# A change to a kernel

A Trainium2 kernel in raw Bass. Each change is traced through the code before it is run; then its result is given, and at the end why.

## The inputs

From the reference program:

~~~python
D_MODEL = 1024
BATCH = 1
SEQ = 256
DEPTH = 4
N_MIXERS = 3
HEAD_DIM = 64
N_HEADS = 12
MIX_WIDTH = N_HEADS * HEAD_DIM
N_MEM = 256
N_MEM_HEADS = 4
MEM_WIDTH = N_MEM_HEADS * HEAD_DIM
ROPE_DIM = HEAD_DIM // 4
ROPE_THETA = 500000.0
POS_OFFSET_RANGE = 8192
IDX_HEADS = 8
IDX_DIM = 64
TOPK_MAX = 256
QBLOCK_A = 64
DIL_PAIRS = ((128, 1), (512, 4), (2048, 16))
B_GROUP_HEADS = 4
B_V_DIM = MIX_WIDTH // B_GROUP_HEADS
MOBA_BLOCK = 256
MOBA_TOPK = 3
QBLOCK_C = 16
D_FF = -(-8 * D_MODEL // (3 * 256)) * 256
ALPHA = (2 * DEPTH) ** 0.25
BETA = (8 * DEPTH) ** -0.25
LN_EPS = 1e-5
WIDTH_A = 3 * MIX_WIDTH + IDX_HEADS * IDX_DIM + IDX_HEADS + IDX_DIM + MEM_WIDTH
WIDTH_BC = 3 * MIX_WIDTH + MEM_WIDTH
DEPTH_2 = 2
PLE_DIM = 256
DA_HEADS = 4
DA_V = 2 * HEAD_DIM
DA_QK = DA_HEADS * 2 * HEAD_DIM
DA_WIDTH = DA_HEADS * DA_V
MLA_HEADS = 8
MLA_NOPE = 64
MLA_ROPE = 32
MLA_V = 64
MLA_Q_RANK = 256
MLA_KV_RANK = 128
MLA_WIDTH = MLA_HEADS * MLA_V
SW_HEADS = 8
SW_KV_HEADS = 2
def setup_inputs(seed=0):
    out = dict(first_inputs(seed))
    for name, value in second_inputs(seed + 1).items():
        if name != "x":
            out[name + "_2"] = value
    return out
def setup_inputs(seed=0):
    import zlib
    import numpy as np
    out = dict(_drawn_inputs(seed))
    spreads = {}
    factors = {'mem_ln_g': 8.0,
     'idx_kn_g': 5.959,
     'idx_kn_b': 6.708,
     'mla_q_norm_2': 5.75,
     'mla_kv_norm_2': 2.772,
     'sw_sinks_2': 5.228}
    for name, (base, spread) in spreads.items():
        noise = np.random.default_rng([zlib.crc32(name.encode()), seed]).standard_normal(out[name].shape)
        drawn = base * np.exp(spread * noise) if base else spread * noise
        out[name] = __import__('jax').numpy.asarray(drawn.astype(out[name].dtype))
    for name, factor in factors.items():
        out[name] = (out[name] * factor).astype(out[name].dtype)
    return out
~~~

## The kernel

This version passes the check below. Parts that the changes do not touch are left out, as marked.

~~~python
import math
from contextlib import ExitStack
import numpy as np
import concourse.bass as bass
from concourse import mybir
F32 = mybir.dt.float32
F32R = mybir.dt.float32r
I32 = mybir.dt.int32
ALU = mybir.AluOpType
ACT = mybir.ActivationFunctionType
AX = mybir.AxisListType
P = 128
T = 2
N = T * P
D = 1024
DEPTH = 4
HD = 64
# ... lines 18 to 20 left out
IDXH = 8
# ... lines 22 to 28 left out
MLA_K = 96
BIAS_HEADS = DA_H + SW_H
REL_BUCKETS = 32
# ... lines 32 to 35 left out
CAUSAL = 384
# ... lines 37 to 49 left out
def t5_bucket_rows():
# ... lines 51 to 53 left out
    half = REL_BUCKETS // 2
# ... lines 55 to 62 left out
def shape_constants():
# ... lines 64 to 66 left out
        both = np.concatenate([keep(q0, k0), keep(q1, k1)], 1)
        return np.where(both, 0.0, NEG).astype(np.float32)
    masks = np.stack([
# ... lines 70 to 87 left out
class Phase:
    def __init__(self, kind, layer=None, chunks=None, t_need=0, batches=None, steps=None, block=None,
                 stage_need=0, bias_need=0, fn=None, n=None, incs=1, act_taken=0, dve_taken=0,
                 act_need=0, src=None, dst=None, low=None, z=None, gain=None, head=None,
                 heads=None, first=0, steps_before=0, index_before=0):
        self.kind = kind
        self.layer = layer
        self.chunks = chunks
        self.t_need = t_need
        self.batches = batches
        self.steps = steps
        self.block = block
        self.stage_need = stage_need
        self.bias_need = bias_need
        self.fn = fn
        self.n = n
        self.incs = incs
        self.act_taken = act_taken
        self.dve_taken = dve_taken
        self.act_need = act_need
        self.src = src
        self.dst = dst
        self.low = low
        self.z = z
        self.gain = gain
        self.head = head
        self.heads = heads
        self.first = first
        self.steps_before = steps_before
        self.index_before = index_before
class Batch:
    def __init__(self, b, moves, dst, split, after, hi=0):
        self.b = b
        self.moves = moves
        self.dst = dst
        self.split = split
        self.after = after
        self.hi = hi
class Chunk:
    def __init__(self, c, index, acts, k_tiles, col, width, how, dst, eng, count, act_taken,
                 dve_taken_before, stage_before, bank, free_when):
        self.c = c
        self.index = index
        self.acts = acts
        self.k_tiles = k_tiles
        self.col = col
        self.width = width
        self.how = how
        self.dst = dst
        self.eng = eng
        self.count = count
        self.act_taken = act_taken
        self.dve_taken_before = dve_taken_before
        self.stage_before = stage_before
        self.bank = bank
        self.free_when = free_when
        self.units = []
        self.last = None
class Unit:
    def __init__(self, u, k0, nk, chunk, weight):
        self.u = u
        self.k0 = k0
        self.nk = nk
        self.chunk = chunk
        self.weight = weight
        self.pre = []
        self.gain = None
# ... lines 155 to 160 stand in the diff
        self.q = q
        self.k = k
        self.v = v
        self.out = out
        self.width = width
        self.dv = dv
        self.scale = scale
        self.flavour = flavour
        self.mask = mask
        self.heads_out = heads_out
        self.pre = pre
        self.v_taken = v_taken
        self.bias_row = bias_row
        self.maps = len(q)
        self.s = 0
        self.i = 0
        self.bank = 0
        self.free_when = []
        self.before = []
        self.fill = []
        self.tb = []
        self.mixed = 0
        self.normal = 0
        self.pool_normal = 0
        self.ahead = []
class Turn:
    def __init__(self, b, j, blocks):
# ... lines 188 to 193 stand in the diff
        self.g = g
        self.b = b
        self.stage = None
class Plan:
    def __init__(self):
        self.phases = []
        self.units = []
        self.chunks = []
        self.n_t = 0
        self.n_hi = 0
        self.n_steps = 0
        self.n_stage = 0
        self.n_taken = {"dve": 0, "act": 0}
        self.n_index = 0
        self.n_mixed = 0
        self.n_normal = 0
        self.n_pool_normal = 0
        self.n_bias = 0
        self.block = 1
        self.k_ready = {"x": [0] * 8, "h": [0] * (FF // P), "s": [0] * 4, "s2": [0] * 4,
                        "mixed": [0] * 8}
        self.out_ready = [0] * 8
        self.bank_held = [None] * 4
        self.pair = 1
        self.fixed_pair = None
    def take_banks(self, bank, n, then):
        waits = []
        for b in range(bank, bank + n):
            if self.bank_held[b] is not None and self.bank_held[b] not in waits:
                waits.append(self.bank_held[b])
            self.bank_held[b] = then
        return waits
    def add(self, kind, **kw):
        ph = Phase(kind, **kw)
        self.phases.append(ph)
        return ph
    def batch(self, source, moves, dst, split, after):
        b = Batch(self.n_t, moves, dst, split, after)
        self.n_t += 1
# ... lines 233 to 236 left out
    def split_batches(self, source, k0, nk, dst, d0, after):
        out = []
        for k in range(0, nk, 4):
            m = min(4, nk - k)
            for t in range(T) if m > 2 else (None,):
# ... lines 242 to 244 left out
                out.append(self.batch(source, moves, (dst, d0 + k, m, P, t), True, when))
            for j in range(m):
                self.k_ready[dst][d0 + k + j] = self.n_t
                if dst == "s" and d0 + k + j >= 2:
                    self.k_ready["s2"][d0 + k + j - 2] = self.n_t
        return out
    def half_batches(self, source, half, dst, after):
        k = 4 * half
        out = [self.batch(source, [(source, t, (k + j) * P, P) for j in range(4)], (dst, k, 4, P, t), True, after[t])
               for t in range(T)]
        self.k_ready[dst][k:k + 4] = [self.n_t] * 4
        return out
    def head_batches(self, source, cols, width, dst, d0, after):
# ... lines 258 to 263 left out
    def open_chunk(self, weight, k_tiles, acts, spec, index, before=None):
        col, width, how, dst = spec
# ... lines 266 to 270 left out
        bank = 2 * self.pair
# ... lines 272 to 286 left out
    def linear(self, weight, k_tiles, acts, chunks, before=None, gains=None):
        ph = self.add("linear", chunks=[])
        for ci, spec in enumerate(chunks):
            ch = self.open_chunk(weight, k_tiles, acts, spec, ci, before)
            ph.chunks.append(ch)
            if ci == 0:
                ch.units[0].gain = gains
        return ph
# ... lines 295 to 300 left out
    def attention(self, steps, layer=None, fill=(), fill_steps=1):
        ph = self.add("attention", t_need=self.n_t, steps=steps, layer=layer, block=self.block, first=self.n_steps,
                      index_before=self.n_index, bias_need=self.n_bias, stage_need=self.n_stage)
# ... lines 304 to 308 left out
        def scores_of(i):
            s = steps[i]
            s.s, s.i = self.n_steps, i
            self.n_steps += 1
            if s.pre is not None:
                s.before = s.pre()
# ... lines 315 to 324 left out
        for i, s in enumerate(steps):
            ahead = 1 if s.maps > 2 or fill and i < fill_steps else 2
            while scored <= min(i + ahead, len(steps) - 1):
                s.ahead.append(scores_of(scored))
                scored += 1
            self.fixed_pair = fill_pair
            while len(s.fill) < per_step and (waiting or opened):
                if not opened:
                    weight, k_tiles, acts, spec = waiting.pop(0)
                    opened += self.open_chunk(weight, k_tiles, acts, spec, 0).units
                s.fill.append(opened.pop(0))
# ... lines 336 to 339 left out
            if self.block == 1:
# ... lines 341 to 345 left out
                for _, tile, _, _ in s.out:
                    self.out_ready[tile] = s.s + 1
            for j in range(1 if s.flavour in ("dilated", "differential") else s.maps):
                s.tb.append(Turn(self.n_t, j, 3 if s.width == CAUSAL else 4))
                self.n_t += 1
        assert not waiting and not opened
        return ph
def plan(w):
# ... lines 354 to 357 left out
    def norm(gain, fn, source, rest="norm_rest", between=None):
# ... lines 359 to 363 left out
        ph = p.stage(rest, gain=gain, incs=2)
        gain.stage = ph.n
        p_gains.append(gain)
        after = norm_src()
# ... lines 368 to 371 left out
        return ("stage", p.n_stage)
    def norm_src():
        return [("stage", p.n_stage - 1), ("stage", p.n_stage)]
    def taken(n=None):
# ... lines 376 to 382 stand in the diff
    p.linear(w["w_mem_kv"][0], 8, "x", [(0, 512, "mem_kv", 0)], second)
    p.add("tables")
    for l in range(1, DEPTH):
        p.linear(w["w_mem_kv"][l], 8, "x", [(0, 512, "mem_kv", l)])
# ... lines 387 to 391 left out
    for l in range(DEPTH):
        kind, j = l % 3, l // 3
        width = 3144 if kind == 0 else 2560
        qm = 2888 if kind == 0 else 2304
        win = (w["w_in_a"], w["w_in_b"], w["w_in_c"])[kind][j]
        src = ("U", width, 0)
        v_a = (2 * MIX, 512)
        load = dict(layer=l, steps_before=p.n_steps)
        if kind == 0:
            lin_copy(win, src, [(2304, 292), (2596, 292)], before=second)
            p.stage("rope_index", src=src, layer=j)
            lin_copy(win, src, [(0, 512)])
            p.add("load_mem_kv", **load)
# ... lines 405 to 414 stand in the diff
            fill = [(win, 8, "x", (2048, 256, "copy", (src, 2048))), (win, 8, "x", (qm, 256, "copy", (src, qm)))]
        else:
            lin_copy(win, src, [(0, 512), (512, 512), (1024, 512)], before=second)
            p.add("load_mem_kv", **load)
            p.stage("rope_heads", src=src)
            lin_copy(win, src, [v_a])
            fill = [(win, 8, "x", (2048, 512, "copy", (src, 2048)))]
            if kind == 1:
                lin_copy(win, src, [(2048, 512)])
# ... lines 424 to 427 left out
        p.transpose(p.head_batches(src, [P * i for i in range(6)], P, "QT", 0, roped)
                    + p.head_batches(src, [MIX + P * i for i in range(6)], P, "KT", 0, roped))
        def memory_tiles(l=l, src=src, qm=qm, v_all=v_all):
            return (p.head_batches(src, [qm, qm + P], P, "QT", 6, ("acc_taken_dve", v_all))
                    + p.head_batches("MKV", [0, P], P, "KT", 6, ("mem_kv_landed", 16 * (l + 1))))
        def pair(i, src, col, tile, **kw):
            return Step(q=[(i, HD * m, HD) for m in range(2)], k=[(i, HD * m, HD) for m in range(2)],
                        v=[(src, col + HD * m, HD, m, 0, HD * m) for m in range(2)], out=[(0, tile, 0, P)], **kw)
        if kind == 1:
            def dilated(b):
                whole, part = 3 * (b // 2) + 2 * (b % 2), 3 * (b // 2) + 1
                at = HD * (b % 2)
                return Step(q=[(2 * g + b // 2, at, HD) for g in range(3)],
                            k=[(2 * g + b // 2, at, HD) for g in range(3)],
                            v=[(src, 2 * MIX + P * whole, P, 0, 0, 0), (src, 2 * MIX + P * part + at, HD, 0, 1, at)],
                            out=[(0, whole, 0, P), (1, part, at, at + HD)], flavour="dilated", v_taken=v_now)
            steps = [dilated(b) for b in range(4)]
        else:
            steps = [pair(i, src, 2 * MIX + P * i, i, mask="selected" if kind == 0 else "causal",
# ... lines 447 to 451 left out
        p.linear(w["w_out"][l], 8, "mixed", [(c, n, "residual", c) for c, n in column_chunks(0, D)], gains=g)
        second = norm(g, "layer_norm", "x")
        chunks, before = [], dict(second)
# ... lines 455 to 461 left out
        for i, (c, n) in enumerate(widths):
            chunks += [(c, n, "silu", ("G",)), (FF + c, n, "up", i)]
            if i:
                before[(2 * i + 1, 0)] = h_batches(i - 1)
        p.linear(w["w_gate_up"][l], 8, "x", chunks, before)
        g = ln_gain("ln2_g", "ln2_b", l)
        k_last = widths[-1][0] // P
        p.linear(w["w_down"][l], FF // P, "h", [(c, n, "residual", c) for c, n in column_chunks(0, D)],
# ... lines 470 to 475 left out
    for l in range(DEPTH_2):
        win = w["w_in_2"][l]
        g = ln_gain("norm_pre_2", None, l)
        p.units[-1].late_gain = g
# ... lines 480 to 482 left out
        def branch(weight, mixed, first, between=()):
# ... lines 484 to 491 left out
        lin_copy(win, da, [(0, 512), (512, 512), (1024, 512)], before=second)
# ... lines 493 to 546 left out
def build(nc, a, out):
# ... lines 548 to 551 left out
    with ExitStack() as ctx:
        def sb(name, shape, dt=F32):
            return ctx.enter_context(nc.sbuf_tensor(name, shape, dt))
        def sem(name):
            return ctx.enter_context(nc.semaphore(name))
# ... lines 557 to 576 left out
        sums = sb("sums", [P, 2, 4])
# ... lines 578 to 580 left out
        with att:
            def sba(name, shape, dt=F32):
                return att.enter_context(nc.sbuf_tensor(name, shape, dt))
            U = sba("U", [P, 7488])
            QT = sba("QT", [P, 8, N])
            KT = sba("KT", [P, 8, N])
            L = sba("L", [P, 2 * 3 * CAUSAL])
# ... lines 588 to 594 left out
        ctx.enter_context(nc.sbuf_tensor("attention_or_ffn", [P, 7488 + 4096 + 6 * CAUSAL + 1024], F32))
        first = ExitStack()
        with first:
            masks = first.enter_context(nc.sbuf_tensor("masks", [P, 4, CAUSAL], F32))
            selected = first.enter_context(nc.sbuf_tensor("selected", [P, CAUSAL], F32))
            scores = first.enter_context(nc.sbuf_tensor("scores", [P, CAUSAL], F32))
# ... lines 601 to 606 left out
        ctx.enter_context(nc.sbuf_tensor("first_or_second", [P, 4 * CAUSAL + 2 * CAUSAL + T * 512 + T * P], F32))
# ... lines 608 to 611 left out
        ops = ctx.enter_context(nc.psum_tensor("ops", [P, 2, 512], F32))
        S = {n: sem(n) for n in (
            "ident_landed", "prologue_landed", "x_landed", "mem_landed", "lambda_terms", "lambda_exp", "angles",
            "trig_done", "rel_ready", "rel_rows_made", "rel_rows_saved", "mem_kv_saved",
            "mem_kv_landed", "bias_landed", "ple_landed", "out_landed", "hi_ready", "lo_ready",
            "unit_used", "acc_taken_dve", "acc_taken_act", "t_ready", "t_hi", "t_taken", "stage",
            "scores_ready", "logits_ready", "max_ready", "probs_ready", "mixed_ready", "pv_ready",
# ... lines 619 to 623 left out
        def rows(src):
            if src == "x":
                return x[:]
            if src == "tmp":
                return tmp[:].rearrange("p (t c) -> p t c", t=T)
            if src == "H":
                return H[:]
            if src == "Y":
                return gain[:, :, 1, :]
            if src == "KI":
                return KI[:].rearrange("p (t c) -> p t c", t=T)
            if src == "MKV":
                return MKV[:].rearrange("p (t c) -> p t c", t=T)
            name, cols, off = src
            buf = {"U": U, "tmp": tmp}[name]
            if name == "tmp":
                off = 0
            return buf[:, off:off + T * cols].rearrange("p (t c) -> p t c", t=T)
# ... lines 642 to 649 left out
        def batch_dst(b, buf):
            _, d0, m, width, t = b.dst
# ... lines 652 to 654 left out
        def batch_src(b):
            _, _, m, width, t = b.dst
# ... lines 657 to 685 left out
        def _(sp):
# ... lines 687 to 697 left out
            sp.dma_start(rows("tmp"), a["mem"][0].rearrange("(t p) d -> p t d", p=P)).then_inc(S["mem_landed"], 16)
# ... lines 699 to 716 left out
        def _(pool):
# ... lines 718 to 738 left out
            for ph in p.phases:
                if ph.kind == "linear":
                    for ch in ph.chunks:
                        for u in ch.units:
                            split_unit(u.u + AHEAD)
                elif ph.kind == "attention":
# ... lines 745 to 750 left out
        def _(act):
            def split_unit(n):
                if n >= len(p.units):
                    return
                u = p.units[n]
# ... lines 756 to 758 left out
                nc.scalar.copy(w_hi[:, n % SPLIT, 0:u.nk, 0:u.chunk.width],
                               raw[:, n % RAW, 0:u.nk, 0:u.chunk.width]).then_inc(S["hi_ready"], 1)
            def batch_hi(b):
                act.wait_ge(S["t_ready"], b.b + 1)
                hi, _, _ = act_split(b.dst[0])
                nc.scalar.copy(batch_dst(b, hi), batch_src(b)).then_inc(S["t_hi"], 1)
# ... lines 765 to 776 left out
            def take_chunk(ch):
                act.wait_ge(S["unit_used"], ch.last + 1)
                act.wait_ge(S["stage"], ch.stage_before)
                if ch.how == "silu":
                    fn = ACT.Silu
                    if ch.dst[0] == "G":
                        dst = G[:, :, 0:ch.width]
                        if ch.index:
                            act.wait_ge(S["acc_taken_dve"], ch.dve_taken_before)
                    else:
                        src, col = ch.dst
                        dst = rows(src)[:, :, col:col + ch.width]
                else:
                    fn = ACT.Sigmoid
                    _, _, col = ch.dst
                    dst = rows("tmp")[:, :, col:col + ch.width]
                    act.wait_ge(S["acc_taken_dve"], ch.dve_taken_before)
                nc.scalar.activation(dst, acc[:, ch.bank:ch.bank + 2, 0:ch.width], fn).then_inc(S["acc_taken_act"], 1)
            def after_unit(u):
# ... lines 796 to 801 stand in the diff
                if s.flavour == "sinks":
                    nc.scalar.activation(sink_exp[:, slot, :], sink_exp[:, slot, :], ACT.Exp)
                for m in range(1 if s.flavour == "dilated" else s.maps):
                    for t in range(T):
                        part = lg[:, :, tile_cols(s, t)] if s.flavour == "dilated" else lg[:, m, tile_cols(s, t)]
# ... lines 807 to 817 left out
            def output_hi(s):
                act.wait_ge(S["pv_ready"], s.s + 1)
                for half, tile, p0, p1 in s.out:
                    hi, _ = act_tile("mixed", tile)
                    ins = nc.scalar.copy(hi[p0:p1], ops[p0:p1, s.s % 2, N * half:N * half + N])
                ins.then_inc(S["out_hi"], 1)
            for ph in p.phases:
                if ph.kind == "linear":
                    for ch in ph.chunks:
# ... lines 827 to 832 stand in the diff
                    nc.scalar.activation(small[:, 0, 4:8], small[:, 0, 0:4], ACT.Exp).then_inc(S["lambda_exp"], 1)
                    act.wait_ge(S["angles"], 1)
                    nc.scalar.activation(trig[:].rearrange("p s t f -> p (s t f)"), L[:, 640:736],
                                         ACT.Sin).then_inc(S["trig_done"], 1)
                    act.wait_ge(S["rel_rows_made"], 1)
                    act.dma_start(rel_rows, L[0:BIAS_HEADS, 1152:1152 + REL_ROW].unsqueeze(1)
                                  .to_broadcast([BIAS_HEADS, P, REL_ROW])).then_inc(S["rel_rows_saved"], 16)
                elif ph.kind == "transpose":
# ... lines 841 to 844 left out
                elif ph.kind == "save_mem_kv":
# ... lines 846 to 848 left out
                elif ph.kind == "load_mem_kv":
                    if ph.layer == 0:
                        act.wait_ge(S["mem_kv_saved"], 16 * DEPTH)
                    else:
                        act.wait_ge(S["pv_ready"], ph.steps_before)
                    act.dma_start(MKV[:], mem_kv[ph.layer]).then_inc(S["mem_kv_landed"], 16)
                elif ph.kind == "load_bias":
                    act.wait_ge(S["logits_ready"], ph.steps_before)
                    act.wait_ge(S["pv_ready"], ph.steps_before)
# ... lines 858 to 861 left out
                    for off, lo, n in ((255, 0, P), (127, P, N)):
                        src = bass.AP(rel_rows.tensor, off + P * REL_ROW * ph.head,
                                      [[REL_ROW - 1, P], [P * REL_ROW, ph.heads], [1, n]])
                        act.dma_start(bias[:, 0:ph.heads, lo:lo + n], src).then_inc(S["bias_landed"], 16)
# ... lines 866 to 881 stand in the diff
                        if s.normal:
                            normalise(s)
                        if s.normal and s.i:
                            output_hi(ph.steps[s.i - 1])
# ... lines 886 to 892 left out
        def _(pe):
            def do_batch(b):
                if b.b >= 2:
                    pe.wait_ge(S["t_taken"], b.b - 1)
                pe.wait_ge(S[b.after[0]], b.after[1])
                for i, (src, t, col, width) in enumerate(b.moves):
# ... lines 899 to 904 stand in the diff
                    for name, count in ch.free_when:
# ... lines 906 to 911 stand in the diff
                    pe.wait_ge(S["t_taken"], u.t_need)
                pe.wait_ge(S["lo_ready"], u.u + 1)
                slot = u.u % SPLIT
                for k in range(u.nk):
# ... lines 916 to 925 left out
            def do_scores(s):
                for b in s.before:
                    do_batch(b)
                if s.before:
                    pe.wait_ge(S["t_taken"], s.before[-1].b + 1)
                for name, count in s.free_when:
                    pe.wait_ge(S[name], count)
                for m in range(s.maps):
                    (qt, base, k), (kt, kbase, _) = s.q[m], s.k[m]
                    for t in range(T):
                        c = tile_cols(s, t)
                        ins = nc.tensor.matmul(acc[:, s.bank + m, c], QT[base:base + k, qt, P * t:P * t + P],
                                               KT[kbase:kbase + k, kt, 0:c.stop - c.start],
                                               start=True, stop=True)
                ins.then_inc(S["scores_ready"], 1)
            def turn(s):
# ... lines 942 to 946 left out
                for tb in s.tb:
# ... lines 948 to 951 left out
                    pe.wait_ge(S["t_taken"], tb.b - 1)
# ... lines 953 to 956 left out
            def do_values(s):
                if s.s >= 2:
                    pe.wait_ge(S["out_taken"], s.s - 1)
                if s.v_taken:
                    pe.wait_ge(S["acc_taken_dve"], s.v_taken)
                if s.normal:
                    pe.wait_ge(S["t_taken"], s.tb[-1].b + 1)
                    for src, col, n, m, half, p0 in s.v:
                        o = ops[p0:p0 + n, s.s % 2, N * half:N * half + N]
                        for kt in range(T):
# ... lines 967 to 971 left out
                            ins = nc.tensor.matmul(o_part, rows(src)[:, kt, col:col + n], blocks,
# ... lines 973 to 975 left out
                for tb, (src, col) in zip(s.tb, s.v):
                    pe.wait_ge(S["t_taken"], tb.b + 1)
                    for t in range(T):
                        o0 = (tb.j * T + t) * s.dv
                        keys = range(T) if s.width == FULL else range(t + 1)
                        for kt in keys:
                            blk = tile_cols(s, t).start + P * kt
                            ins = nc.tensor.matmul(ops[:, s.s % 2, o0:o0 + s.dv], PT[:, tb.j, blk:blk + P],
                                                   rows(src)[:, kt, col:col + s.dv],
# ... lines 985 to 987 left out
            for ph in p.phases:
                if ph.kind == "transpose":
                    for b in ph.batches:
                        do_batch(b)
                elif ph.kind == "linear":
                    for ch in ph.chunks:
                        for u in ch.units:
                            do_unit(u)
                elif ph.kind == "tables":
                    pe.wait_ge(S["prologue_landed"], 16 * len(PRO))
# ... lines 998 to 1018 stand in the diff
                        pe.wait_ge(S["index_relu"], ph.index_before)
                    do_scores(ph.steps[0])
                    for s in ph.steps:
                        for other in s.ahead:
# ... lines 1023 to 1030 left out
        def _(dve):
            v = nc.vector
            chain = [0]
            def link(ins):
                chain[0] += 1
                ins.then_inc(S["dve_chain"], 1)
                dve.wait_ge(S["dve_chain"], chain[0])
            def rsqrt(y, var, n):
# ... lines 1039 to 1042 left out
                for _ in range(3):
# ... lines 1044 to 1061 left out
            def norm_apply(src, dst, g, cols, done=None):
                gg, bb = g
                for t in range(T):
                    ins = v.scalar_tensor_tensor(out=src[:, t, cols], in0=src[:, t, cols],
                                                 scalar=mean_var[:, 2 * t:2 * t + 1], in1=gg[:, cols],
                                                 op0=ALU.subtract, op1=ALU.mult)
                link(ins)
                for t in range(T):
                    ins = v.scalar_tensor_tensor(out=dst[:, t, cols], in0=src[:, t, cols], scalar=rs[:, t:t + 1],
                                                 in1=bb[:, cols], op0=ALU.mult, op1=ALU.add)
# ... lines 1072 to 1075 left out
            def rms_scale(src, width):
                ms = small[:, 1, 0:2]
                for t in range(T):
                    ins = v.tensor_tensor_reduce(out=L[:, t * width:(t + 1) * width], in0=src[:, t, :],
# ... lines 1080 to 1093 left out
            def rms_post(cols, g, done):
                z = rows("tmp")
                rms_apply(z, z, g, cols)
                for t in range(T):
                    v.tensor_tensor(x[:, t, cols], x[:, t, cols], z[:, t, cols], ALU.add).then_inc(done, 1)
# ... lines 1099 to 1110 left out
            def tables():
# ... lines 1112 to 1138 left out
                v.tensor_tensor(L[0:BIAS_HEADS, 1152:1152 + REL_ROW], ops[0:BIAS_HEADS, 0, 0:REL_ROW],
                                L[0:BIAS_HEADS, 1536:1536 + REL_ROW], ALU.add).then_inc(S["rel_rows_made"], 1)
# ... lines 1141 to 1154 left out
            def take_batch(b):
                ps = batch_src(b)
                if b.split:
                    hi, lo, _ = act_split(b.dst[0])
                    dve.wait_ge(S["t_hi"], b.hi)
                    ins = v.tensor_tensor(batch_dst(b, lo), ps, batch_dst(b, hi).bitcast(F32), ALU.subtract)
                else:
                    dve.wait_ge(S["t_ready"], b.b + 1)
                    ins = v.tensor_copy(batch_dst(b, {"QT": QT, "KT": KT}[b.dst[0]]), ps)
                ins.then_inc(S["t_taken"], 1)
            def take_chunk(ch):
# ... lines 1166 to 1168 left out
                if ch.how == "copy":
# ... lines 1170 to 1173 left out
                    ins = v.tensor_copy(rows(src)[:, :, col:col + ch.width], ps)
                elif ch.how == "mem_kv":
                    l = ch.dst
                    ins = v.tensor_copy(rows(("U", 512, 1024 * l)), ps)
                elif ch.how == "residual":
                    c = slice(ch.dst, ch.dst + ch.width)
                    y = rows("tmp")
# ... lines 1181 to 1189 left out
                elif ch.how in ("branch_first", "branch"):
                    dve.wait_ge(S["acc_taken_act"], ch.act_taken)
                    c = slice(ch.dst, ch.dst + ch.width)
                    y, gate = rows("Y")[:, :, c], rows("tmp")[:, :, c]
                    if ch.how == "branch_first":
                        ins = v.tensor_tensor(y, gate, ps, ALU.mult)
                    else:
                        link(v.tensor_tensor(gate, gate, ps, ALU.mult))
# ... lines 1198 to 1225 stand in the diff
                    link(ins)
                    for t, c in ((0, slice(0, P)), (1, slice(P, CAUSAL))):
                        ins = v.match_replace(scores[:, c], best[:, t, :], scores[:, c], SENTINEL)
                    link(ins)
                if rounds[1] < TOPK // 8:
                    v.memset(small[:, 7, 0:1], 0.0).then_inc(done, 1)
                    return
                link(v.tensor_scalar(selected[:], scores[:], SENTINEL, NEG, ALU.not_equal, ALU.mult))
                v.tensor_tensor(selected[:], selected[:], masks[:, 0, :], ALU.add).then_inc(done, 1)
            def do_stage(ph):
# ... lines 1236 to 1239 left out
                if fn == "mem_norm":
                    dve.wait_ge(S["mem_landed"], 16)
                    m = rows("tmp")
# ... lines 1243 to 1249 left out
                elif fn == "layer_norm":
                    dve.wait_ge(S["acc_taken_dve"], ph.dve_taken)
                    norm_scale(D, LN_EPS)
                    norm_now[0] = (rows("tmp"), x[:], gains(ph.gain))
# ... lines 1254 to 1256 left out
                elif fn == "rope_index":
                    dve.wait_ge(S["acc_taken_dve"], ph.dve_taken)
                    r = rows(ph.src)
# ... lines 1260 to 1263 left out
                    norm_scale(HD, LN_EPS)
                    norm_apply(ki, ki, (knorm[:, ph.layer, 0, :], knorm[:, ph.layer, 1, :]), slice(0, HD))
                    rope(ki.unsqueeze(2), 1, 0, 8)
                    twice = rows("KI").rearrange("p t (m d) -> p t m d", m=2)
                    v.tensor_copy(twice, ki.unsqueeze(2).to_broadcast([P, T, 2, HD]))
                    rope(r[:, :, 2304:2816].rearrange("p t (n d) -> p t n d", d=HD), IDXH, 0, 8)
                    wi = r[:, :, 2816:2816 + IDXH]
                    v.tensor_scalar(wi, wi, (IDXH * HD) ** -0.5, None, ALU.mult).then_inc(done, 1)
                elif fn == "rope_heads":
                    dve.wait_ge(S["acc_taken_dve"], ph.dve_taken)
                    rope(rows(ph.src)[:, :, 0:2 * MIX].rearrange("p t (n d) -> p t n d", d=HD), 2 * HEADS, 0, 8)
# ... lines 1275 to 1277 left out
                elif fn == "rms_pre":
# ... lines 1279 to 1281 left out
                    rms_apply(x[:], rows("tmp"), norm_now[0], HALF[0], done)
                elif fn == "rms_pre_rest":
                    rms_apply(x[:], rows("tmp"), norm_now[0], HALF[1], done)
                elif fn == "rms_post":
                    dve.wait_ge(S["acc_taken_dve"], ph.dve_taken)
                    rms_scale(rows("tmp"), D)
# ... lines 1288 to 1298 left out
                elif fn == "sub_norm":
                    dve.wait_ge(S["out_taken"], ph.steps_before)
# ... lines 1301 to 1308 left out
                    heads = o.rearrange("p t (h e) -> p t h e", e=P)
# ... lines 1310 to 1314 left out
                    v.tensor_tensor(o, o, rows(ph.src)[:, :, 1536:2048], ALU.mult).then_inc(done, 1)
                elif fn == "gate_mixed":
                    dve.wait_ge(S["out_taken"], ph.steps_before)
# ... lines 1318 to 1320 left out
                    v.tensor_tensor(o, o, rows(src)[:, :, col:col + 512], ALU.mult).then_inc(done, 1)
# ... lines 1322 to 1330 left out
                elif fn == "latent_rope_q":
                    dve.wait_ge(S["acc_taken_dve"], ph.dve_taken)
                    heads = rows(ph.src).rearrange("p t (n d) -> p t n d", d=MLA_K)
                    rope(heads[:, :, :, HD:MLA_K], MLA_H, 8, 16)
                    v.memset(small[:, 7, 0:1], 0.0).then_inc(done, 1)
                elif fn == "latent_keys":
                    dve.wait_ge(S["t_ready"], ph.t_need)
                    heads = rows(ph.dst).rearrange("p t (n d) -> p t n d", d=MLA_K)
# ... lines 1339 to 1353 left out
            def attention(ph):
# ... lines 1355 to 1398 left out
                def combine(s):
                    lg, slot = step_logits(s), s.s % 2
                    dve.wait_ge(S["probs_ready"], s.s + 1)
                    if s.s >= 2:
                        dve.wait_ge(S["out_taken"], s.s - 1)
# ... lines 1404 to 1426 left out
                def take_turns(s):
                    for tb in s.tb:
                        dve.wait_ge(S["t_ready"], tb.b + 1)
                        v.tensor_copy(PT[:, tb.j, 0:tb.blocks * P],
                                      tps[:, tb.b % 2, 0:tb.blocks * P]).then_inc(S["t_taken"], 1)
                def outputs(s):
                    slot, rc = s.s % 2, recips[:, s.s % 2, :]
                    if s.normal:
                        dve.wait_ge(S["out_hi"], s.normal)
                        for half, tile, p0, p1 in s.out:
                            hi, lo = act_tile("mixed", tile)
                            ins = v.tensor_tensor(lo[p0:p1], ops[p0:p1, slot, N * half:N * half + N],
                                                  hi[p0:p1].bitcast(F32), ALU.subtract)
                        ins.then_inc(S["out_taken"], 1)
                        return
                    dve.wait_ge(S["pv_ready"], s.s + 1)
                    dst = rows(s.heads_out)[:, :, s.out:s.out + (s.dv if s.mixed else P)]
                    if s.flavour == "differential":
                        ins = v.tensor_copy(dst, ops[:, slot, 0:T * P].rearrange("p (t e) -> p t e", t=T))
                    else:
                        o = ops[:, slot, 0:4 * HD].rearrange("p (m t e) -> p m t e", m=2, t=T)
                        r4 = rc.rearrange("p (m t) -> p m t", m=2).unsqueeze(3).to_broadcast([P, 2, T, HD])
                        ins = v.tensor_tensor(dst.rearrange("p t (m e) -> p m t e", m=2), o, r4, ALU.mult)
                    ins.then_inc(S["out_taken"], 1)
                logits(ph.steps[0])
                maxima(ph.steps[0])
                for s in ph.steps:
                    for other in s.ahead:
                        for b in other.before:
# ... lines 1456 to 1467 left out
            for ph in p.phases:
                if ph.kind == "stage":
                    do_stage(ph)
                elif ph.kind == "transpose":
                    for b in ph.batches:
                        take_batch(b)
                elif ph.kind == "linear":
                    for ch in ph.chunks:
# ... lines 1476 to 1487 stand in the diff
def kernel(**inputs):
    import concourse.bacc as bacc
    from concourse.bass_utils import run_bass_kernel_spmd
    nc = bacc.Bacc("TRN2", target_bir_lowering=False, num_devices=1)
    arrays, aps = {}, {}
    given = {k: np.ascontiguousarray(v) for k, v in inputs.items()}
    for name, arr in {**given, **shape_constants()}.items():
        arrays[f"in_{name}"] = arr
        aps[name] = nc.dram_tensor(f"in_{name}", arr.shape, mybir.dt.from_np(arr.dtype), kind="ExternalInput").ap()
    out = nc.dram_tensor("out", (1, N, D), F32, kind="ExternalOutput").ap()
# ... lines 1498 to 1500 left out
~~~

## The check

Each version is built for the chip and then run in the instruction-level simulator with its race detector on. The run must end, and the outputs must be finite and agree with the reference within bounds. A version can fail by a data race, a semaphore race, a deadlock, NaN or inf, wrong values, a read of memory that it has not written, or a refusal by the build. The simulator fills memory that was never written with NaN and refuses most reads of bytes that still belong to an earlier tile.

## Change 1, to the kernel above

~~~diff
--- before.py
+++ after.py
@@ -155,6 +155,7 @@
         self.late_gain = None
         self.t_need = 0
         self.out_need = 0
+        self.index = []
 class Step:
     def __init__(self, q, k, v, out, width=CAUSAL, dv=HD, scale=SCALE, flavour="plain", mask=None,
                  heads_out=None, pre=None, v_taken=0, bias_row=0):
@@ -188,6 +189,14 @@
         self.b = b
         self.j = j
         self.blocks = blocks
+class IndexGroup:
+    def __init__(self, n, t, heads, src, t_need, steps_before):
+        self.n = n
+        self.t = t
+        self.heads = heads
+        self.src = src
+        self.t_need = t_need
+        self.steps_before = steps_before
 class Gain:
     def __init__(self, j, g, b):
         self.j = j
@@ -376,7 +385,7 @@
         return ("acc_taken_dve", p.n_taken["dve"] if n is None else n)
     def lin_copy(win, src, cols, dst0=None, before=None):
         at = cols[0][0] if dst0 is None else dst0
-        p.linear(win, 8, "x", [(c, n, "copy", (src, at + c - cols[0][0])) for c, n in cols], before)
+        return p.linear(win, 8, "x", [(c, n, "copy", (src, at + c - cols[0][0])) for c, n in cols], before)
     g = ln_gain("mem_ln_g", "mem_ln_b", None)
     p.first_gain = g
     second = norm(g, "mem_norm", "tmp")
@@ -405,10 +414,18 @@
             p.transpose(p.head_batches(src, [2304 + P * i for i in range(4)], P, "QT", 0, stage_src())
                         + p.head_batches("KI", [0], P, "KT", 0, stage_src()))
             lin_copy(win, src, [(512, 512)])
-            p.add("index_scores", t_need=p.n_t, src=src, first=p.n_index, steps_before=p.n_steps)
-            p.n_index += 2 * IDXH
+            groups = []
+            for t in range(T):
+                per_bank = 512 // (P * (t + 1))
+                for h in range(0, IDXH, per_bank):
+                    groups.append(IndexGroup(p.n_index, t, range(h, h + per_bank), src, p.n_t, p.n_steps))
+                    p.n_index += 1
+            index_units = lin_copy(win, src, [(1024, 512)]).chunks[0].units
+            for u in index_units:
+                left = len(index_units) - (u.u - index_units[0].u)
+                for _ in range(-(-len(groups) // left)):
+                    u.index.append(groups.pop(0))
             p.stage("top_k", src=(0, 4))
-            lin_copy(win, src, [(1024, 512)])
             p.stage("rope_heads", src=src)
             p.stage("top_k", src=(4, 8))
             lin_copy(win, src, [v_a])
@@ -796,6 +813,12 @@
                 split_unit(u.u + AHEAD)
                 if u.u == u.chunk.last and u.chunk.eng == "act":
                     take_chunk(u.chunk)
+            def index_relu(g):
+                act.wait_ge(S["index_ready"], g.n + 1)
+                if g.n >= 2:
+                    act.wait_ge(S["index_added"], g.n - 1)
+                nc.scalar.activation(L[:, 512 * (g.n % 2):512 * (g.n % 2) + 512], ops[:, g.n % 2, :],
+                                     ACT.Relu).then_inc(S["index_relu"], 1)
             def exponentials(s):
                 lg, slot = step_logits(s), s.s % 2
                 act.wait_ge(S["max_ready"], s.s + 1)
@@ -827,6 +850,8 @@
                         for u in ch.units:
                             for b in u.pre:
                                 batch_hi(b)
+                            for g in u.index:
+                                index_relu(g)
                             after_unit(u)
                 elif ph.kind == "tables":
                     act.wait_ge(S["lambda_terms"], 1)
@@ -866,16 +891,6 @@
                 elif ph.kind == "load_ple":
                     act.dma_start(rows(("U", 256, 3072)), a["p_2"][ph.layer, 0].rearrange("(t p) d -> p t d", p=P)
                                   ).then_inc(S["ple_landed"], 16)
-                elif ph.kind == "index_scores":
-                    for i in range(2 * IDXH):
-                        n = ph.first + i
-                        t = i // IDXH
-                        act.wait_ge(S["index_ready"], n + 1)
-                        if n >= 2:
-                            act.wait_ge(S["index_added"], n - 1)
-                        w = P * (t + 1)
-                        nc.scalar.activation(L[:, 512 * (n % 2):512 * (n % 2) + w], ops[:, n % 2, 0:w],
-                                             ACT.Relu).then_inc(S["index_relu"], 1)
                 elif ph.kind == "attention":
                     exponentials(ph.steps[0])
                     for s in ph.steps:
@@ -899,6 +914,20 @@
                     ins = nc.tensor.transpose(tps[0:width, b.b % 2, P * i:P * i + P],
                                               rows(src)[:, t, col:col + width], ident[:])
                 ins.then_inc(S["t_ready"], 1)
+            def index_scores(g):
+                pe.wait_ge(S["t_taken"], g.t_need)
+                pe.wait_ge(S["rel_rows_made"], 1)
+                if g.steps_before:
+                    pe.wait_ge(S["out_taken"], g.steps_before)
+                if g.n >= 2:
+                    pe.wait_ge(S["index_relu"], g.n - 1)
+                w = P * (g.t + 1)
+                for i, h in enumerate(g.heads):
+                    base = HD * (h % 2)
+                    ins = nc.tensor.matmul(ops[:, g.n % 2, w * i:w * i + w],
+                                           QT[base:base + HD, h // 2, P * g.t:P * g.t + P],
+                                           KT[base:base + HD, 0, 0:w], start=True, stop=True)
+                ins.then_inc(S["index_ready"], 1)
             def do_unit(u):
                 ch = u.chunk
                 if u.k0 == 0:
@@ -906,6 +935,8 @@
                         pe.wait_ge(S[name], count)
                 for b in u.pre:
                     do_batch(b)
+                for g in u.index:
+                    index_scores(g)
                 if u.out_need:
                     pe.wait_ge(S["out_taken"], u.out_need)
                 else:
@@ -998,21 +1029,6 @@
                     nc.tensor.matmul(ops[0:BIAS_HEADS, 0, 0:REL_ROW], L[0:REL_BUCKETS, 1024:1024 + BIAS_HEADS],
                                      L[0:REL_BUCKETS, 1152:1152 + REL_ROW], start=True, stop=True
                                      ).then_inc(S["rel_ready"], 1)
-                elif ph.kind == "index_scores":
-                    pe.wait_ge(S["t_taken"], ph.t_need)
-                    pe.wait_ge(S["rel_rows_made"], 1)
-                    if ph.steps_before:
-                        pe.wait_ge(S["out_taken"], ph.steps_before)
-                    for i in range(2 * IDXH):
-                        n = ph.first + i
-                        t, h = i // IDXH, i % IDXH
-                        base = HD * (h % 2)
-                        if n >= 2:
-                            pe.wait_ge(S["index_relu"], n - 1)
-                        w = P * (t + 1)
-                        nc.tensor.matmul(ops[:, n % 2, 0:w], QT[base:base + HD, h // 2, P * t:P * t + P],
-                                         KT[base:base + HD, 0, 0:w], start=True, stop=True
-                                         ).then_inc(S["index_ready"], 1)
                 elif ph.kind == "attention":
                     pe.wait_ge(S["t_taken"], ph.t_need)
                     if ph.index_before:
@@ -1198,28 +1214,28 @@
                         ins = v.tensor_tensor(y, y, gate, ALU.add)
                 ins.then_inc(S["acc_taken_dve"], 1)
             norm_now = [None]
-            index_done = [0]
             saved = [False]
-            def index_scores(ph):
-                wi = rows(ph.src)[:, :, 2816:2816 + IDXH]
-                for i in range(2 * IDXH):
-                    t, h = i // IDXH, i % IDXH
-                    n = index_done[0]
-                    w = P * (t + 1)
-                    dst = scores[:, 0:P] if t == 0 else scores[:, P:CAUSAL]
-                    relu = L[:, 512 * (n % 2):512 * (n % 2) + w]
-                    dve.wait_ge(S["index_relu"], n + 1)
+            def index_add(g):
+                wi = rows(g.src)[:, :, 2816:2816 + IDXH]
+                w = P * (g.t + 1)
+                dst = scores[:, 0:P] if g.t == 0 else scores[:, P:CAUSAL]
+                dve.wait_ge(S["index_relu"], g.n + 1)
+                for i, h in enumerate(g.heads):
+                    at = 512 * (g.n % 2) + w * i
+                    relu, weight = L[:, at:at + w], wi[:, g.t, h:h + 1]
                     if h == 0:
-                        ins = v.tensor_scalar(dst, relu, wi[:, t, 0:1], None, ALU.mult)
+                        ins = v.tensor_scalar(dst, relu, weight, None, ALU.mult)
                     else:
-                        ins = v.scalar_tensor_tensor(out=dst, in0=relu, scalar=wi[:, t, h:h + 1], in1=dst,
+                        ins = v.scalar_tensor_tensor(out=dst, in0=relu, scalar=weight, in1=dst,
                                                      op0=ALU.mult, op1=ALU.add)
-                    ins.then_inc(S["index_added"], 1)
-                    index_done[0] += 1
-                    dve.wait_ge(S["index_added"], index_done[0])
-                link(v.tensor_tensor(scores[:], scores[:], masks[:, 0, :], ALU.add))
+                    if h != g.heads[-1]:
+                        link(ins)
+                ins.then_inc(S["index_added"], 1)
+                dve.wait_ge(S["index_added"], g.n + 1)
             def top_k(rounds, done):
                 best = small[:, 4:6, 0:8]
+                if rounds[0] == 0:
+                    link(v.tensor_tensor(scores[:], scores[:], masks[:, 0, :], ALU.add))
                 for _ in range(*rounds):
                     for t, c in ((0, slice(0, P)), (1, slice(P, CAUSAL))):
                         ins = v.max(best[:, t, :], scores[:, c])
@@ -1476,12 +1492,12 @@
                         for u in ch.units:
                             for b in u.pre:
                                 take_batch(b)
+                            for g in u.index:
+                                index_add(g)
                         if ch.eng == "dve":
                             take_chunk(ch)
                 elif ph.kind == "tables":
                     tables()
-                elif ph.kind == "index_scores":
-                    index_scores(ph)
                 elif ph.kind == "attention":
                     attention(ph)
 _CONSTS = ("c_ident", "c_masks", "c_inv", "c_onehot", "c_relmask")
~~~

### Trace

1. The hunks in order.
 - `Unit` gains `self.index = []`.
 - New class `IndexGroup(n, t, heads, src, t_need, steps_before)`.
 - `lin_copy` returns the phase.
 - Plan: the `index_scores` phase goes; groups are hung on the units of `lin_copy(win, src, [(1024, 512)])`, which now precedes the first `top_k`.
 - ACT: `index_relu(g)` reads `ops[:, g.n % 2, :]`, writes 512 columns of `L`; semaphores `index_ready`, `index_added`, `index_relu`. It is called before `after_unit(u)`, and the old branch goes.
 - PE: `index_scores(g)` writes several column blocks of `ops[:, g.n % 2]`, called in `do_unit`; the old branch goes.
 - DVE: `index_add(g)` replaces `index_scores(ph)`; the mask add moves into `top_k`.
 - DVE phase loop: `index_add` runs after each unit's `pre`; the old branch goes.

2. Plan arithmetic. For t=0, `per_bank = 512 // 128` = 4, giving heads 0-3 and 4-7. For t=1, 512 // 256 = 2, giving four groups, 0-1 to 6-7. Six groups per layer; kind 0 occurs at l=0 and l=3, so n runs 0-5 and 6-11. `p.linear` ends with `return ph`, and one spec gives one chunk, so `.chunks[0].units` exists. How many units a chunk has is left out. With four, `left` is 4, 3, 2, 1 and the pops are ceil(6/4)=2, ceil(4/3)=2, ceil(2/2)=1, 1. With two they are 3 and 3. The last unit has `left` 1 and pops everything left. Nothing is dropped, provided unit numbers are consecutive, as their use as a running index into `p.units` implies.

3. Do the semaphore units still agree? `index_ready` rises once per group (`ins` is the last matmul), `index_relu` once, `index_added` once (only the last head's instruction). PE at n=2 waits `index_relu >= 1`, which is group 0 evacuated from bank 0. At n=5 it waits for 4, group 3 of bank 1. At n=11 it waits for 10, group 9. ACT at n=2 waits `index_added >= 1`, group 0 read out of `L[0:512]`. DVE waits `g.n + 1` on `index_relu`. Attention waits `index_relu >= ph.index_before`, filled from `n_index`: 6, then 12. A leftover count of 16 per layer would hang; none remains in the printed lines. One increment after four matmuls is enough, since the Trainium skill's TensorE page states that matmuls complete in program order.

4. Can the engines wait on each other in a ring? In a unit PE runs `free_when`, `pre`, the groups, then the unit's matmuls. ACT runs `batch_hi`, the groups' relus, then `after_unit`. DVE runs every unit's groups, then `take_chunk`. PE at group 2 needs relu 0, which needs only matmul group 0. ACT at group 2 needs add 0, which DVE can do once relu 0 is done, having already taken chunk (512, 512). Unit u's `hi_ready` comes from the ACT's `split_unit(u.u + AHEAD)` of an earlier unit, so a relu of unit u is not in front of it. The relu needs PE only up to the groups, which precede unit u's matmuls. `take_chunk` is behind all adds, and PE does not need it until after this chunk's matmuls. No cycle.

5. PSUM contents. t=0 writes columns 0, 128, 256, 384 with w=128; t=1 writes 0 and 256 with w=256. All 512 columns are written before ACT reads the whole bank. Each matmul has `start=True`: does the later one spoil the earlier block? The PSUM page says the flag clears bits over the bank, not data, and nothing accumulates here. `do_scores` puts two such blocks in one `acc` bank as well. Values survive.

6. Row tiles. `base = HD * (h % 2)` alternates between partitions 0 and 64, with K=64. Formerly head 0 went to bank 0 and head 1 to bank 1. Now heads 0 and 1 go back to back into one bank, disjoint columns, same output partitions. The PSUM page warns that two TensorE writes from different row tiles into one bank × quadrant raise a collision on the chip, and nothing here waits between the two matmuls. `do_scores` keeps its maps at bases 0 and 64 in separate banks, so no printed line shows the same pattern passing. On silicon this is a true hazard. In the check, the two writes come from one in-order queue and touch disjoint bytes. Whether the race detector models concurrent row tiles is not settled by the code. This stays open as the main risk.

7. The `ops` neighbours. The first matmul keeps `rel_rows_made >= 1` against the table's use of `ops[.., 0, ..]` and `out_taken >= steps_before` against the earlier layers' attention outputs. Both waits of the removed block are carried over, with `t_taken >= g.t_need` taken after the transposes of index queries and keys. Later value matmuls are held by `index_before`.

8. `L` now takes the full 0:1024 rather than 256 columns of each half. Who else uses those bytes at that time? The angles at 640:736 and the table data from 1024 belong to the `tables` phase, and the rope and norm scratch to DVE stages. ACT writes only after `index_ready`, hence after `t_taken` reached a count that DVE raises behind `rope_index` in its queue, and those batches wait for the stage itself. Afterwards `top_k`, `rope_heads` and the logits run on DVE behind `index_add`, which waited for every relu. `L` has 2304 columns, so 1024 fit. Closed.

9. DVE arithmetic. For group 0 the slices are `at` = 0, 128, 256, 384; head 0 uses `tensor_scalar` to start `dst`, the others add. Group 1 starts at head 4 and adds on. Group 2 (t=1) starts `scores[:, 128:384]` with head 0. Between heads `link(ins)` waits on `dve_chain`; the last head instead increments `index_added` and DVE waits for it. So every read-modify-write of `scores` is ordered. `weight` is a [128, 1] slice of `wi`, columns 2816-2823; the chunk (1024, 512) writes `U` columns 1024-1535 and does not touch it.

10. The moved mask add. `top_k` with `rounds` (0, 4) adds the mask once, linked before `v.max`; (4, 8) does not repeat it. The result matches the old sum. Moving the linear phase before `top_k` only brings its copy earlier; `rope_heads` still follows that copy.

11. `QT` and `KT` reuse. The next transposes overwrite tiles that the index matmuls read. DVE does those writes after `index_add`, which follows relu, which follows the matmuls. No write overtakes a read. `Unit.index` is empty for all other units.

12. Weighing. Counts, banks, `L` slots and arithmetic close. The riskiest new access is the second head's write into the bank the first is still writing from the other row half; for the check it is closed by queue order and by the disjoint columns `w * i:w * i + w`, with `index_ready` on the last matmul. If the detector does model row-tile conflicts, the failure would be a bank conflict. The forecast is a pass, with that as the main doubt.

Verdict before the run: it passes the check (chance of passing: 77 in 100).

### Result

The version failed with a data race.

~~~text
PsumBankConflict: PSUM bank conflict (core 0): PE WRITE(ops) and the earlier PE WRITE(ops) both use PSUM bank 6, partitions 0-31, and nothing orders them: the earlier instruction is PE instruction #428 and engine PE is only synchronized with PE instructions through #379. PSUM collision: two Tensor Engine matmuls from different row tiles (stationary operands at SBUF partitions 0 and 64, tiling mode 64x128) write the same PSUM bank quadrant (partitions 0-127 and 0-127) without ordering. The PE array runs different row tiles of one tiling mode concurrently; on trn2 this is NRT error 1004 (PSUM_COLLISION) at 4 or more fp32 columns per matmul and silently wrong sums at 1-2 columns.
Prior Instruction I-6573 :  PE Matmult wait:S[rel_rows_made]>=1 out=[dt.float32@ops_set:[[1024, 128], [1, 128]]] in=[dt.float32@KT_set:[[2048, 64], [1, 128]], dt.float32@QT_set:[[2048, 64], [1, 128]]] start_tensor_calc=True stop_tensor_calc=True tile_size=(64, 128) tile_position=(0, 0) 
Current Instruction I-6574 :  PE Matmult out=[dt.float32@ops_set+128:[[1024, 128], [1, 128]]] in=[dt.float32@KT_set+131072:[[2048, 64], [1, 128]], dt.float32@QT_set+131072:[[2048, 64], [1, 128]]] start_tensor_calc=True stop_tensor_calc=True tile_size=(64, 128) tile_position=(64, 0) 
~~~

## Trying a fix

Step 6 found this fault: I-6573 and I-6574 are heads 0 and 1 of group 0, at partitions 0 and 64, both writing bank 6. Each group needs heads of one parity; `index_relu` already orders bank reuse. Both `t` values need it.

~~~diff
--- before.py
+++ after.py
@@ -418,6 +418,7 @@
             for t in range(T):
                 per_bank = 512 // (P * (t + 1))
+                by_base = [*range(0, IDXH, 2), *range(1, IDXH, 2)]
                 for h in range(0, IDXH, per_bank):
-                    groups.append(IndexGroup(p.n_index, t, range(h, h + per_bank), src, p.n_t, p.n_steps))
+                    groups.append(IndexGroup(p.n_index, t, by_base[h:h + per_bank], src, p.n_t, p.n_steps))
                     p.n_index += 1
             index_units = lin_copy(win, src, [(1024, 512)]).chunks[0].units
~~~

Groups become 0,2,4,6 and 1,3,5,7 for t=0, and 0,2; 4,6; 1,3; 5,7 for t=1. Each keeps one row tile, and six groups per layer keep every count. Head 0 still starts each sum. The new risk is a changed fp32 addition order, which could flip a near tie in `top_k`; a hidden second fault is also possible. A pass is the likelier result. Chance of passing: 88 in 100.

The patched version passed the check.

The pass confirms that groups of one parity satisfy the race detector, and that the new order of the fp32 additions stays within the bounds; the patched version was not run on a chip. The patch cures the fault: no group mixes row tiles, and no wait was added. It keeps the packing and gives up only the ascending head order within each sum. `do_scores` already gives its maps separate banks, so no other printed place needs mending.

## Why change 1 failed

The rule is in the message and on the Trainium skill's PSUM page: different row tiles of one tiling mode run concurrently and may not write one bank × quadrant unordered. In the passing kernel `n % 2` equalled `h % 2`, since `IDXH` is 8, an even number, and each layer adds `2 * IDXH` to `n`, so each row tile always had its own bank.

A chip would be harmed: these matmuls write 128 or 256 columns, and the page measured error 1004 from 4 columns up.

The trace in hindsight. Step 6 found the pair and the hazard, then left open "Whether the race detector models concurrent row tiles". Step 12 closed it for the check "by queue order and by the disjoint columns". Neither closes it. The PSUM page describes collisions by bank × quadrant, not by address. The in-order completion cited in step 3 supports the single increment only; it does not keep two row tiles from writing in the same cycles.

The printed code sufficed: `base = HD * (h % 2)` beside the fixed `g.n % 2`, with only `ins.then_inc(S["index_ready"], 1)` after the loop. Step 6 even recorded that heads 0 and 1 formerly used separate banks, which was the protection being removed. The check runs with its race detector on and fails a version for a data race, so a failure by a data race was the forecast to make. The trace named no second fault, and the patched version showed none.

To carry over. When a change packs several small-K matmuls into one PSUM bank, list each one's stationary start partition and output quadrants: if two that write a common quadrant come from different row tiles of one tiling mode with no wait ordering them, disjoint columns and queue order do not prevent a collision. Check whether the old bank index was tied to the row tile by parity.
